# A change to a kernel

A Trainium2 kernel in raw Bass for eight cores. Each change is traced through the code before it is run; then its result is given, and at the end why.

## The inputs

From the reference program:

~~~python
D_MODEL = 1024
BATCH = 2
SEQ = 8192
DEPTH = 2
DEC_BATCH = 128
DEC_SEQ = 8
PAST_LEN = 16384
N_A_LAYERS = DEPTH // 2
N_B_LAYERS = DEPTH - N_A_LAYERS
HEAD_DIM = 64
N_HEADS = D_MODEL // HEAD_DIM
N_KV_HEADS = N_HEADS // 4
GROUP = N_HEADS // N_KV_HEADS
WINDOW = 128
Q_BLOCK = 128
ROPE_THETA = 500000.0
ROT_DIM = HEAD_DIM // 4
CONV_WIDTH = 3
D_FF = 2816
N_SUB = 3
EPS = 1e-6
NEG = -1e30
def setup_inputs(seed: int = 0) -> dict:
    key = jax.random.key(seed)
    ks = jax.random.split(key, 26)
    f32 = jnp.float32
    D = D_MODEL
    w_buf = min(WINDOW, PAST_LEN)
    def nrm(k, shape, scale):
        return jax.random.normal(k, shape, f32) * scale
    return {
        'x_prompt': nrm(ks[0], (BATCH, SEQ, D), 1.0),
        'x_sample': nrm(ks[1], (DEC_BATCH, DEC_SEQ, D), 1.0),
        'state_conv': nrm(ks[2], (N_A_LAYERS, DEC_BATCH, CONV_WIDTH - 1, D), 1.0),
        'cache_k_win': nrm(ks[3], (DEC_BATCH, w_buf, N_KV_HEADS, HEAD_DIM), 1.0),
        'cache_v_win': nrm(ks[4], (DEC_BATCH, w_buf, N_KV_HEADS, HEAD_DIM), 1.0),
        'c_prompt': nrm(ks[5], (BATCH, D), 1.0),
        'c_sample': nrm(ks[6], (DEC_BATCH, D), 1.0),
        'norm_g': 1.0 + nrm(ks[7], (DEPTH, N_SUB, D), 0.02),
        'w_ada': nrm(ks[8], (DEPTH, D, 3 * N_SUB * D), 0.5 * D ** -0.5),
        'b_ada': nrm(ks[9], (DEPTH, 3 * N_SUB * D), 0.02),
        'w_ffn_gate': nrm(ks[10], (DEPTH, 2, D, D_FF), D ** -0.5),
        'w_ffn_up': nrm(ks[11], (DEPTH, 2, D, D_FF), D ** -0.5),
        'w_ffn_down': nrm(ks[12], (DEPTH, 2, D_FF, D), D_FF ** -0.5),
        'conv_w_in': nrm(ks[13], (N_A_LAYERS, D, 3 * D), D ** -0.5),
        'conv_w': nrm(ks[14], (N_A_LAYERS, CONV_WIDTH, D), CONV_WIDTH ** -0.5),
        'conv_w_out': nrm(ks[15], (N_A_LAYERS, D, D), D ** -0.5),
        'kv_norm_g': 1.0 + nrm(ks[16], (D,), 0.02),
        'w_ada_kv': nrm(ks[17], (D, 2 * D), 0.5 * D ** -0.5),
        'b_ada_kv': nrm(ks[18], (2 * D,), 0.02),
        'w_k': nrm(ks[19], (D, N_KV_HEADS * HEAD_DIM), D ** -0.5),
        'w_v': nrm(ks[20], (D, N_KV_HEADS * HEAD_DIM), D ** -0.5),
        'attn_w_q': nrm(ks[21], (N_B_LAYERS, D, N_HEADS * HEAD_DIM), D ** -0.5),
        'attn_sinks': nrm(ks[22], (N_B_LAYERS, N_HEADS), 1.0),
        'attn_w_o': nrm(ks[23], (N_B_LAYERS, N_HEADS * HEAD_DIM, D), (N_HEADS * HEAD_DIM) ** -0.5),
        'final_norm_g': 1.0 + nrm(ks[24], (D,), 0.02),
    }
~~~

## The kernel

This version passes the check below. Parts that the changes do not touch are left out, as marked.

~~~python
import numpy as np
from contextlib import ExitStack
import concourse.bass as bass
import concourse.mybir as mybir
from concourse.bass_utils import run_bass_kernel_spmd
F32 = mybir.dt.float32
BF16 = mybir.dt.bfloat16
AF = mybir.ActivationFunctionType
ALU = mybir.AluOpType
D = 1024
DFF = 2816
NCORE = 8
T = 2306
SLOT = 12288
EPS = 1e-6
NEG = -1e30
NG0, KVG, FNG, BADA, CW, FLAG, SINK, SINKS, NSINK, NSINKS, NV = 0, 48, 56, 64, 224, 248, 249, 265, 269, 285, 269
MCOLS = 880
MUSED = 760
class Tile:
    def __init__(self, ti, c0, n, samp):
        self.ti, self.c0, self.n, self.samp = ti, c0, n, samp
        self.p0, self.pn = c0 + samp, n - samp
T0 = [Tile(0, 0, 258, 128)] + [Tile(1 + k, 258 + 512 * k, 512, 0) for k in range(4)]
T1 = [Tile(0, 0, 128, 128)] + T0[1:]
EARLY = [0, 1, 2, 3, 4]
LATE = [1, 2, 3, 4, 0]
TABLES = (54, 55)
SUBS = [(0, 0), (0, 1), (0, 2), "kv", (1, 0), (1, 1), (1, 2)]
MODSLOT = {(0, 0): 0, (0, 1): 1, (0, 2): 2, "kv": 0, (1, 0): 1, (1, 1): 2, (1, 2): 0, "final": 0}
BANKS = {"G": (0, 1), "U": (2, 3), "D": (4, 5, 6), "N": (7,), "S": (1, 2, 3, 4), "P": (0,)}
class Unit:
    def __init__(self, kind, t=None, i=0, part=None, norm=None, k=0):
        self.kind, self.t, self.i, self.part, self.norm, self.k = kind, t, i, part, norm, k
class Norm:
    def __init__(self, sub, no):
        self.sub, self.no, self.ab = sub, no, no % 2
def weave(lead, trail):
    out, n = [], len(lead)
    for a, u in enumerate(lead):
        out.append(u)
        out += trail[len(trail) * a // n:len(trail) * (a + 1) // n]
    return out
def make_order():
    parts, order = [], []
    later = {}
    clock = [0]
    ada_units = []
    def part(kind, **kw):
        p = dict(kind=kind, load=len(parts), **kw)
        parts.append(p)
        return p
    def ffn(layer, w, sizes, tiles, orders):
        f0 = 0
        out = []
        for F, o in zip(sizes, orders):
            out.append(part("ffn", layer=layer, which=w, f0=f0, F=F, tiles=[tiles[x] for x in o]))
            f0 += F
        return out
# ... lines 60 to 66 left out
    ao = part("attno", tiles=[T1[x] for x in LATE])
    f11 = ffn(1, 1, (4, 4, 2, 4, 4, 4), T1, [[1, 2, 0, 3, 4]] + [LATE] * 5)
    norms = {s: Norm(s, n) for n, s in enumerate(SUBS + ["final"])}
# ... lines 70 to 77 left out
    queue = []
    def squares(nm, t):
        out = []
        for j in range(8):
            out.append(Unit("sq", t, j, norm=nm))
            out[-1].pool = nm.sub not in ((1, 2), "final") and (nm.sub != (0, 0) or t.ti > 1)
            if j:
                out.append(Unit("nm", t, j - 1, norm=nm))
        return out + [Unit("nm", t, 7, norm=nm)]
    def to_h(nm, t):
        if nm.sub == "final":
            return [Unit("rs", t, norm=nm)], [Unit("yo", t, j, norm=nm) for j in range(8)]
        out = [Unit("hh", t, j, norm=nm) for j in range(8)] if t.pn else []
        return [Unit("rs", t, norm=nm)], out + ([Unit("hs", t, norm=nm)] if t.samp else [])
    def at(step, early, late):
        e, l = later.setdefault(step, ([], []))
        e += early
        l += late
    def adas(n):
        out = []
        for _ in range(min(n, len(queue))):
            u = queue.pop(0)
            out.append(u)
            if u.k + 2 < n_ada and u.k not in TABLES:
                out.append(Unit("aload", k=u.k + 2))
            if u.i == len(ada_of[u.norm.sub]) - 1 and u.norm.no:
                out.append(Unit("md", norm=u.norm))
        return out
    def emit(main, n_adas=0):
        early, late = later.pop(clock[0], ([], []))
        side = early + late + adas(n_adas)
        clock[0] += 1
        if not main:
            order.extend(side)
            return
        order.extend(weave(main, side))
    prev = []
    def normal(parts_, make, nxt, ada_rate, lag=2):
        nonlocal prev
        for pi, p in enumerate(parts_):
            for ti, t in enumerate(p["tiles"]):
                lead, trail = make(p, t)
                main = weave(lead, prev)
                if p["kind"] == "ffn" and p["layer"] == 1 and p["which"] == 0 and p["f0"] == 4 and ti == 2:
                    main.insert(0, Unit("mload"))
                if ti == 1 and 1 <= p["load"] and p["load"] + 1 < len(parts):
                    main.insert(len(main) // 2, Unit("load", part=parts[p["load"] + 1]))
                prev = trail
                if pi == len(parts_) - 1 and nxt:
                    hand_on(nxt, t, lag)
                emit(main, ada_rate(clock[0]))
    def hand_on(nxt, t, lag=2):
        tt = T1[t.ti] if nxt == "final" or (nxt != "kv" and nxt[0] == 1) else t
        at(clock[0] + lag, [], squares(norms[nxt], tt))
        a, b = to_h(norms[nxt], tt)
        at(clock[0] + lag + 1, a, b)
    def ffn_step(p, t):
        return [Unit("gu", t, f, p) for f in range(p["F"])], [Unit("dn", t, i, p) for i in range(8)]
    def conv_step(p, t):
        return [Unit("cina", t, 0, p), Unit("cinb", t, 0, p), Unit("cina", t, 1, p), Unit("cinb", t, 1, p)], [Unit("co", t, i, p) for i in range(8)]
    order.append(Unit("load", part=f00[0]))
    g = [ffn_step(f00[0], t) for t in T0]
    S = [squares(norms[0, 0], t) for t in T0]
    RH = [to_h(norms[0, 0], t) for t in T0]
    order.extend(S[0] + RH[0][0])
    order.extend(ada_of[0, 0][:8] + [Unit("aload", k=8), Unit("aload", k=9), Unit("md", norm=norms[0, 0])])
    order.extend(RH[0][1] + S[1] + RH[1][0])
    queue += ada_of[0, 0][8:] + ada_of[0, 1]
    order.extend(weave(g[0][0], RH[1][1]))
    order.extend(weave(g[1][0], S[2]) + [Unit("load", part=f00[1])] + adas(4))
    order.extend(weave(g[0][1], RH[2][0] + RH[2][1]))
    order.extend(weave(weave(g[2][0], g[1][1]), S[3] + RH[3][0] + RH[3][1]))
    order.extend(weave(weave(g[3][0], g[2][1]), S[4] + RH[4][0] + RH[4][1]))
    order.extend(weave(g[4][0], g[3][1]))
    prev = g[4][1]
    normal(f00[1:], ffn_step, (0, 1), lambda c: 1 if c % 2 == 0 else 0)
    queue += ada_of[0, 2]
    normal(cv, conv_step, (0, 2), lambda c: 1 if len(queue) else 0)
    order.append(Unit("cso"))
    queue += ada_of["kv"] + ada_of[1, 0]
    normal(f01[:-1], ffn_step, None, lambda c: 1 if len(queue) else 0)
    L = [ffn_step(f01[-1], T0[x]) for x in LATE]
    K = [[Unit("kk", T0[x], c, kv) for c in range(2)] + [Unit("vv", T0[x], b, kv) for b in range(4 if x else 2)] for x in LATE]
    F = [ffn_step(f10[0], T1[x]) for x in LATE]
    SS = [squares(norms["kv"], T0[x]) for x in LATE]
    RH = [to_h(norms["kv"], T0[x]) for x in LATE]
    H1 = [to_h(norms[1, 0], T1[x])[1] for x in LATE]
    order.extend(weave(L[0][0], prev))
    order.extend(weave(L[1][0], L[0][1] + [Unit("load", part=f10[0])]))
    order.extend(weave(weave(L[2][0], L[1][1]), SS[0] + RH[0][0]))
    order.extend(weave(weave(L[3][0], L[2][1]), RH[0][1] + SS[1]))
    order.extend(weave(K[0] + L[3][1], RH[1][0] + RH[1][1]))
    order.extend(weave(L[4][0], H1[0] + SS[2]))
    order.extend(weave(K[1] + weave(F[0][0], L[4][1]), RH[2][0] + RH[2][1] + H1[1]))
    order.extend(weave(K[2] + weave(F[1][0], F[0][1]), SS[3] + RH[3][0] + RH[3][1] + H1[2]))
    order.extend(weave(K[3] + weave(F[2][0], F[1][1]), SS[4] + RH[4][0] + RH[4][1] + H1[3]))
    order.extend(weave(K[4] + weave(F[3][0], F[2][1]), H1[4] + [Unit("load", part=f10[1])] + [Unit("aload", k=k + 2) for k in TABLES]))
    order.extend(weave(F[4][0], F[3][1]))
    prev = F[4][1]
    queue += ada_of[1, 1] + ada_of[1, 2]
    normal(f10[1:], ffn_step, (1, 1), lambda c: 1 if len(queue) else 0)
    def q_units(t, kcs):
        return [Unit("qq", t, 4 * kc + j, aq) for kc in kcs for j in range(4)]
    q0 = q_units(T1[1], (0,))
    emit(weave(q0, prev), 12)
    order.append(Unit("load", part=ao))
    prev = []
    stream = []
    def att(s):
        out = []
        for lag, stage in ((0, 0), (1, 1), (3, 2), (4, 3)):
            if 0 <= s - lag < len(stream):
                out.append(stream[s - lag][stage])
        return out
    phases = [(T1[1], 0), (T1[1], 1), (T1[2], 0), (T1[2], 1), (T1[0], 0), (T1[3], 1), (T1[3], 0), (T1[4], 1), (T1[4], 0)]
    for t, kc in phases:
        for k in range(4 if t.ti == 0 else 8):
            stream.append([Unit(x, t, k, part=ao, k=len(stream)) for x in ("as", "ar", "at", "av")])
            for u in stream[-1]:
                u.kc = kc
    own_q = {0: (1,), 2: (1,), 5: (0,), 7: (0,)}
    next_q = {1: (T1[2], (0,)), 3: (T1[0], (0, 1)), 4: (T1[3], (1,)), 6: (T1[4], (1,))}
    o_proj = {2: T1[1], 4: T1[2], 5: T1[0], 7: T1[3]}
    s = 0
    for pi, (t, kc) in enumerate(phases):
        n = 4 if t.ti == 0 else 8
        fill = {k: [] for k in range(n)}
        if pi in own_q:
            for k, u in enumerate(q_units(t, own_q[pi])):
                fill[k // 2].append(u)
        if pi in next_q:
            qs = q_units(*next_q[pi])
            for k, u in enumerate(qs):
                fill[k * n // len(qs)].append(u)
        if pi in o_proj:
            for k in range(8):
                fill[3 + k * (n - 3) // 8].append(Unit("oo", o_proj[pi], k, ao))
            hand_on((1, 2), o_proj[pi], 1)
        if pi == 7:
            fill[3].append(Unit("load", part=f11[0]))
        main = []
        for k in range(n):
            main += att(s) + fill[k]
            s += 1
        emit(main)
    for _ in range(4):
        order.extend(att(s))
        s += 1
    prev = [Unit("oo", T1[4], k, ao) for k in range(8)]
    hand_on((1, 2), T1[4], 1)
    normal(f11, ffn_step, "final", lambda c: 0)
    emit(prev)
    for _ in range(3):
        emit([])
    return order, parts, ada_of
def bank_use(u):
    if u.kind == "gu":
        return {"G": 1, "U": 1}
    if u.kind == "cina":
        return {"G": 1, "U": 2}
    if u.kind in ("dn", "co", "oo", "ada", "kk", "vv", "qq"):
        return {"D": 1}
    if u.kind == "as":
        return {"S": 2}
    if u.kind == "at":
        return {"P": 1}
    if u.kind == "av":
        return {"D": 1 if u.t.samp or u.i % 2 == 1 else 0}
    return {}
def build():
    nc = bass.Bass("TRN2", target_bir_lowering=False, dynamic_dma_scratch_size=4096)
    es = ExitStack()
    with es:
        def sem(name):
            return es.enter_context(nc.semaphore(name))
        def din(name, shape):
            return nc.dram_tensor(name, shape, F32, kind="ExternalInput").ap()
        def dout(name, shape):
            return nc.dram_tensor(name, shape, F32, kind="ExternalOutput").ap()
        xin = din("xin", [128, 8, T])
        cin = din("cin", [128, 8, 17])
# ... lines 259 to 283 left out
        def sb(name, shape, dt):
            return es.enter_context(nc.sbuf_tensor(name, shape, dt))
        X = sb("X", [128, 8, T], F32)
        Hb = sb("Hb", [128, 8, T], BF16)
        RING = [sb("ring%d" % i, [128, SLOT], BF16) for i in range(2)]
        ADAR = [sb("adar%d" % i, [128, 2048], BF16) for i in range(2)]
        MODALL = sb("MODALL", [128, 3, 24, 17], F32)
        MODS = [MODALL[:, i, :, :] for i in range(3)]
        MASKS = MODALL[:, :, :, :].rearrange("p s c b -> p (s c b)").bitcast(BF16)[:, 816:816 + MCOLS]
        SC = sb("SC", [128, 8, 17], BF16)
        Ab = [sb("Ab%d" % i, [128, 8, 17], F32) for i in range(2)]
        Gb = sb("Gb", [128, 8, 17], F32)
        VEC = sb("VEC", [128, NV + 20], F32)
        IDB = sb("IDB", [128, 128], BF16)
        ONES = sb("ONES", [128, 128], BF16)
        AB = [sb("ab%d" % i, [128, 4, 512], BF16) for i in range(2)]
        SG = [sb("sg%d" % i, [128, 512], F32) for i in range(2)]
        TMPA = sb("TMPA", [128, 1536], F32)
        TMP = [TMPA[:, 512 * i:512 * i + 512] for i in range(3)]
        RST = sb("RST", [128, 128], F32)
        SQ = [sb("sq%d" % i, [128, 512], BF16) for i in range(2)]
        STAT = sb("STAT", [128, 4, 6, 4], F32)
        PR = [sb("pr%d" % i, [128, 1024], BF16) for i in range(2)]
        KV = sb("KV", [128, 9220], BF16)
        RS = [sb("rs%d" % i, [128, 512], F32) for i in range(2)] + [PR[1][:, :].bitcast(F32)]
        KT = KV[:, 0:2 * T].rearrange("p (c t) -> p c t", c=2)
        V = KV[:, 2 * T:2 * T + 4608].rearrange("p (b d) -> p b d", b=18)
        KVF = KV[:, :].bitcast(F32)
        UB = [[KVF[:, (2 * jl + s) * 516:(2 * jl + s + 1) * 516] for s in range(2)] for jl in range(2)]
        CVB = [KVF[:, 2064 + 512 * i:2576 + 512 * i] for i in range(2)]
        SCS = KVF[:, 3088:3344].rearrange("p (j c) -> p j c", j=8)
        CSOS = KVF[:, 3344:3600].rearrange("p (j c) -> p j c", j=8)
        CSOP = KVF[:, 3600:3616].rearrange("p (j c) -> p j c", j=8)
        ZB = [PR[i][:, :].rearrange("p (c n) -> p c n", c=2) for i in range(2)]
        KO = PR[0][:, 0:512].bitcast(F32).rearrange("p (c n) -> p c n", c=2)
        VO = PR[0][:, 512:1024].bitcast(F32)
        PB = [ADAR[i // 2][:, i % 2 * 1024:i % 2 * 1024 + 1024].rearrange("p (i t k) -> p i t k", i=4, t=2) for i in range(4)]
        XB = X[:, :, :].rearrange("p a b -> p (a b)").bitcast(BF16).rearrange("p (a b) -> p a b", a=8)
        PT = [PR[i][:, :].rearrange("p (i q) -> p i q", i=8) for i in range(2)] + [XB[:, :, 256 + 128 * i:384 + 128 * i] for i in range(2)]
        QT = [AB[i] for i in range(2)]
        QZ = AB[0][:, :, :].rearrange("p a b -> p (a b)").rearrange("p (c b e j q) -> p c b e j q", c=2, b=16, e=2, j=4)
        bk = [es.enter_context(nc.psum_tensor("bk%d" % i, [128, 512], F32)) for i in range(8)]
        def bank(cls, n):
            return bk[d_bank[n] if cls == "D" else BANKS[cls][n % len(BANKS[cls])]]
        g_full, g_read = sem("g_full"), sem("g_read")
        u_full, u_read = sem("u_full"), sem("u_read")
        d_full, d_read = sem("d_full"), sem("d_read")
# ... lines 331 to 348 left out
        order, parts, ada_of = make_order()
        def s3(ap):
            return ap.rearrange("p (b i) -> p b i", b=16)
        def bc8(ap16):
            return ap16.unsqueeze(2).broadcast_to([128, 16, 8])
        def slot(part):
            return RING[part["load"] % 2]
        def ffn_w(part):
            s, n = slot(part), part["F"] * 128
            return (s[:, 0:8 * n].rearrange("p (k f) -> p k f", k=8), s[:, 8 * n:16 * n].rearrange("p (k f) -> p k f", k=8),
                    s[:, 16 * n:24 * n].rearrange("p (f d) -> p f d", f=part["F"]))
        def conv_w(part):
            s = slot(part)
            return [s[:, q * 2048:(q + 1) * 2048].rearrange("p (k f) -> p k f", k=8) for q in range(3)] + [s[:, 6144:8192].rearrange("p (c d) -> p c d", c=2)]
        def kv_w(part):
            s = slot(part)
            return s[:, 6144:8192].rearrange("p (k d) -> p k d", k=8), s[:, 8192:10240].rearrange("p (k d) -> p k d", k=8)
        def attn_w(part):
            s = slot(part)
            w = s[:, 0:8192].rearrange("p (k d) -> p k d", k=8)
            if part["kind"] == "attnq":
                return w, s[:, 8192:12288].rearrange("p (c b k) -> p c b k", c=2, b=16)
            return w, s[:, 8192:12288].rearrange("p (b d) -> p b d", b=16)
        def loads(part):
            s, kind = slot(part), part["kind"]
            if kind == "ffn":
                n = part["F"] * 3072
                src = wffn_d[part["layer"]][part["which"]][part["f0"] * 128 * 3072:(part["f0"] + part["F"]) * 128 * 3072].rearrange("(p f) -> p f", p=128)
                both = [(s[:, 6144:10240], wkv_d)] if "with_kv" in part else []
                return [(s[:, a * n // 3:(a + 1) * n // 3], src[:, a * n // 3:(a + 1) * n // 3]) for a in range(3)] + both
            if kind == "conv":
                return [(s[:, a:a + 4096], wconv_d[part["p"]][:, a:a + 4096]) for a in (0, 4096)]
            w, c = (wq_d, kct_d) if kind == "attnq" else (wo_d, vct_d)
            return [(s[:, 0:4096], w[:, 0:4096]), (s[:, 4096:8192], w[:, 4096:8192]), (s[:, 8192:12288], c)]
        ring_at, filled = {}, [0, 0]
        for p in parts:
            filled[p["load"] % 2] += 16 * len(loads(p))
            ring_at[p["load"]] = filled[p["load"] % 2]
        def ada_w(k):
            s = RING[1][:, k * 2048:(k + 1) * 2048] if k < 6 else ADAR[k % 2][:, :]
            return s.rearrange("p (k f) -> p k f", k=8)
        def rope_tab(u):
            return ADAR[u.tbl % 2][:, :].bitcast(F32).rearrange("p (a b) -> p a b", a=2)
        at = {"G": 0, "U": 0, "D": 0, "S": 0, "P": 0}
        n_ab = n_sg = n_h = n_hs = n_xs = n_tmp = n_sq = n_rs = n_k = n_q = n_kr = n_tap = n_y = n_hh = 0
        ab_of, ab_end, ab_uend = {}, {}, {}
        tmp_free, sg_free, rs_of, rs_free, sums_no = {}, {}, {}, {}, {}
        h_now, h_read, x_now, ada_d = {}, {}, {}, {}
        z_end, z_no = {}, {}
        sq_of, n_sq_by = {}, [0, 0]
        ab_md, mod_md = {}, {}
        qt_u = {0: 0, 1: 0}
        kv_tbl, q_tbl = {}, {}
        pt_free = {}
        part_end = {}
        d_bank, d_prev, d_last = {}, {}, {}
        first_s = [n for n, u in enumerate(order) if u.kind == "as"][0]
        last_oo = [n for n, u in enumerate(order) if u.kind == "oo"][-1]
        for t in T0:
            for j in range(8):
                x_now[t.ti, j] = (x_in[t.ti], 16)
        for place, u in enumerate(order):
            u.G, u.U, u.D, u.S, u.P = at["G"], at["U"], at["D"], at["S"], at["P"]
            for c, n in bank_use(u).items():
                at[c] += n
                if c == "D" and n:
                    b = BANKS["D"][1 + u.D % 2] if first_s <= place <= last_oo else BANKS["D"][u.D % 3]
                    d_bank[u.D], d_prev[u.D] = b, d_last.get(b)
                    d_last[b] = u.D
                if c == "S" and u.S == 0:
                    s4_free = d_last[BANKS["S"][3]] + 1
            ti = u.t.ti if u.t else None
            if u.part:
                part_end[u.part["load"]] = (at["U"], at["D"])
            if u.kind in ("gu", "cina", "kk", "vv", "qq"):
                u.h = dict(h_now[ti])
                h_read[ti] = (u_full, u.U + 1) if u.kind == "gu" else ((u_full, u.U + 2) if u.kind == "cina" else (d_full, u.D + 1))
            if u.kind == "gu":
                if u.i == 0:
                    ab_of[u.part["load"], ti] = n_ab
                    n_ab += 1
                u.ab = ab_of[u.part["load"], ti]
                ab_uend[u.ab] = u.U + 1
                u.abfree = ab_end.get(u.ab - 2, 0)
# ... lines 433 to 436 left out
            if u.kind == "dn":
                u.ab = ab_of[u.part["load"], ti]
                ab_end[u.ab] = u.D + 1
            if u.kind == "cina":
                if u.i == 0:
                    z_no[u.part["load"], ti] = len(z_no)
                u.z = z_no[u.part["load"], ti]
                if ti:
                    n_tap += 1
                u.tap = n_tap
                u_b = u.U + 1
            if u.kind == "cinb":
                u.U, u.z, u.tap = u_b - 1, z_no[u.part["load"], ti], n_tap
                ab_uend["z", u.z] = u.U + 2
                u.zfree = z_end.get(u.z - 2, 0)
            if u.kind == "co":
                u.z = z_no[u.part["load"], ti]
                z_end[u.z] = u.D + 1
            if u.kind in ("dn", "co", "oo"):
                u.xs_before = n_xs
                if u.t.samp:
                    n_xs += 1
                    u.xs = n_xs
                    x_now[ti, u.i] = (xs_done, n_xs)
                else:
                    x_now[ti, u.i] = (d_read, u.D + 1)
            if u.kind == "oo":
                h_read[ti] = (d_full, u.D + 1)
            if u.kind == "sq":
                if u.i == 0:
                    sums_no[u.norm.no, ti] = n_sq // 8
# ... lines 468 to 472 left out
            if u.kind == "nm":
                u.N = sums_no[u.norm.no, ti]
                u.no = 8 * u.N + u.i
            if u.kind == "rs":
                u.no = n_rs
                n_rs += 1
                if u.norm.sub == "kv":
                    u.rs = [1, 2, 3, 4, 0].index(ti) % 3
                else:
                    u.rs = n_rs % 2
                rs_of[u.norm.sub, ti] = (u.rs, u.no)
                u.free = rs_free.get(u.rs)
            if u.kind in ("hh", "hs", "yo"):
                u.rs, u.rsno = rs_of["kv" if u.norm.sub == (1, 0) else u.norm.sub, ti]
            if u.kind in ("hh", "hs"):
                u.hfree = h_read.get(ti)
                if u.kind == "hh":
# ... lines 490 to 492 left out
                    n_h += 1
                    rs_free[u.rs] = (tmp_full, n_hh)
                    tmp_free[u.tmp] = (h_done, n_h)
                else:
# ... lines 497 to 502 left out
                    u.no = n_hs
                    rs_free[u.rs] = tmp_free[u.tmp] = tmp_free[u.tmp + 1] = (hs_done, n_hs)
                h_now[ti] = {h_done: n_h if u.t.pn else 0, hs_done: n_hs if u.t.samp else 0}
                ab_md[u.norm.ab] = mod_md[MODSLOT[u.norm.sub]] = (n_h, n_hs)
                if u.norm.sub == (1, 0):
                    at_h = (n_h, n_hs)
            if u.kind == "yo":
                n_y += 1
                u.no = n_y
                rs_free[u.rs] = (y_full, n_y)
            if u.kind == "md":
                u.abfree = ab_md.get(u.norm.ab)
            if u.kind == "ada":
                ada_d[u.k] = u.D + 1
                u.modfree = mod_md.get(MODSLOT[u.norm.sub])
            if u.kind in ("kk", "qq"):
                u.tmp = n_tmp
                n_tmp += 2
                if u.kind == "kk":
                    n_k += 1
                    u.no = n_k
                else:
                    n_q += 1
                    u.no = n_q
                for x in range(2):
                    tmp_free[u.tmp + x] = (k_done, n_k) if u.kind == "kk" else (q_done, n_q)
            if u.kind == "kk" and u.i == 0:
                kv_tbl[ti] = len(kv_tbl)
            if u.kind == "kk":
                u.tbl = kv_tbl[ti]
            if u.kind == "qq":
                if ti not in q_tbl:
                    q_tbl[ti] = (len(q_tbl), n_q)
                u.tbl, u.tbl_q = q_tbl[ti]
                u.qfree = qt_u[u.i // 4 if ti else 0]
            if u.kind == "as":
                qt_u[u.kc if ti else 0] = u.S + 2
            if u.kind == "av":
                pt_free[u.k] = u.dend = u.D + 1
        sample_u = [u.S + 2 for u in order if u.kind == "as" and u.t.samp][-1]
        before_s = [(u.G, u.U) for u in order if u.kind == "as"][0]
        at_gate = [u.D + 1 for u in order if u.kind == "dn" and u.part["layer"] == 1 and u.part["which"] == 0][0]
        qn, q_seen = {}, 0
        for u in order:
            if u.kind == "qq":
                q_seen += 1
                qn[u.t.ti, u.i // 4] = q_seen
        ot_full = {}
        for u in order:
            if u.kind == "av":
                ot_full[u.t.ti] = u.dend
        s_last = [u.S + 2 for u in order if u.kind == "as"][-1]
        kk_last = [u for u in order if u.kind == "kk"][-1]
        qq_last = [u for u in order if u.kind == "qq"][-1]
        ada_last = [u.D + 1 for u in order if u.kind == "ada"][-1]
        sg_before_q = [u.U + 1 for u in order if u.kind == "gu" and u.part["layer"] == 1 and u.part["which"] == 0][-1]
        at_ab = [u.ab for u in order if u.kind == "dn" and u.part["layer"] == 1 and u.part["which"] == 0][-1]
        block = es.enter_context(nc.Block())
        @block.tensor
        def _(e):
            def take_g(n):
                if n >= 2:
                    e.wait_ge(g_read, n - 1)
                return bank("G", n)
            def take_u(n):
                if n >= 2:
                    e.wait_ge(u_read, n - 1)
                return bank("U", n)
            def take_d(n):
                if d_prev[n] is not None:
                    e.wait_ge(d_read, d_prev[n] + 1)
                return bank("D", n)
            def take_s(n):
                if n < 4:
                    e.wait_ge(u_read, before_s[1])
                    e.wait_ge(g_read, before_s[0])
                    e.wait_ge(d_read, s4_free)
                else:
                    e.wait_ge(s_read, n - 3)
                return bank("S", n)
            def mm8(out, w, mv):
                for kk in range(8):
                    ins = e.matmul(out, w(kk), mv(kk), start=kk == 0, stop=kk == 7)
                return ins
            def wait_h(u):
                for s, v in u.h.items():
                    if v:
                        e.wait_ge(s, v)
            def wait_ring(p):
                e.wait_ge(ring_in[p["load"] % 2], ring_at[p["load"]])
            e.wait_ge(ones_set, 1)
            started = set()
            for u in order:
                kind, t = u.kind, u.t
                if kind in ("gu", "cina", "kk", "qq") and u.part["load"] not in started:
                    started.add(u.part["load"])
                    wait_ring(u.part)
                if kind == "gu":
                    Wg, Wu, _ = ffn_w(u.part)
                    if u.i == 0:
                        wait_h(u)
                        if u.part["layer"] == 1 and u.part["which"] == 1 and u.part["f0"] == 0:
                            e.wait_ge(s_read, s_last)
                            e.wait_ge(pt_read, s_last // 2)
                    b = take_g(u.G)
                    mm8(b[:, :t.n], lambda kk: Wg[:, kk, u.i * 128:(u.i + 1) * 128], lambda kk: Hb[:, kk, t.c0:t.c0 + t.n]).then_inc(g_full, 1)
# ... lines 609 to 646 left out
                elif kind == "nm":
                    if u.i == 0 and u.N >= 1:
                        e.wait_ge(n_read, u.N)
                    e.wait_ge(*sq_of[u.no])
                    e.matmul(bank("N", 0)[:, :t.n], ONES[:, :], SQ[u.no % 2][:, :t.n], start=u.i == 0, stop=u.i == 7).then_inc(sq_used, 1)
                elif kind == "kk":
                    Wk, _ = kv_w(u.part)
                    if u.i == 0:
                        wait_h(u)
                    b = take_d(u.D)
                    mm8(b[:, :t.n], lambda kk: Wk[:, kk, u.i * 128:(u.i + 1) * 128], lambda kk: Hb[:, kk, t.c0:t.c0 + t.n]).then_inc(d_full, 1)
                elif kind == "vv":
                    Wv = kv_w(u.part)[1]
                    c0 = t.c0 + 128 * u.i if t.ti else (0, 130)[u.i]
                    b = take_d(u.D)
                    mm8(b[:, 0:256], lambda kk: Hb[:, kk, c0:c0 + 128], lambda kk: Wv[:, kk, :]).then_inc(d_full, 1)
                elif kind == "qq":
                    Wq, _ = attn_w(u.part)
                    wait_h(u)
                    b = take_d(u.D)
                    mm8(b[:, :t.n], lambda kk: Wq[:, kk, u.i * 128:(u.i + 1) * 128], lambda kk: Hb[:, kk, t.c0:t.c0 + t.n]).then_inc(d_full, 1)
                elif kind == "as":
                    bs = [take_s(u.S), take_s(u.S + 1)]
                    if u.k == 0:
                        e.wait_ge(k_done, kk_last.no)
                        e.wait_ge(masks_in, 16)
                        e.wait_ge(idb_in, 16)
                    if t.samp:
                        KC = attn_w(parts[u.part["load"] - 1])[1]
                        e.wait_ge(q_done, qn[t.ti, 1])
                        for i in range(4):
                            bb, b_ = bs[i // 2][:, (i % 2) * 256:(i % 2) * 256 + 256], 4 * u.i + i
                            m = MASKS[:, 384:384 + 2 * (248 - 8 * b_)].rearrange("p (t k) -> p t k", t=2)[:, :, 0:128]
                            e.matmul(bb.rearrange("p (t k) -> p t k", t=2), IDB[:, :], m, start=i % 2 == 0, stop=False)
                            for kc in range(2):
                                qz = QZ[:, kc, b_, :, :, :].rearrange("p e j q -> p (e j q)")
                                e.matmul(bb[kc * 64:(kc + 1) * 64, 0:128], qz, KC[:, kc, b_, :], start=False, stop=False)
                                ins = e.matmul(bb[kc * 64:(kc + 1) * 64, 128:256], qz, KT[:, kc, 0:128], start=False, stop=i % 2 == 1)
                            if i % 2 == 1:
                                ins.then_inc(s_full, 1)
                    else:
                        e.wait_ge(q_done, qn[t.ti, u.kc])
                        blk, jj = u.i // 2, u.i % 2
                        k0 = t.c0 + 128 * blk - 128
                        if t.ti == 1 and blk == 0:
                            m = MASKS[:, 0:512].rearrange("p (t k) -> p t k", t=2)[:, :, 0:128]
                        else:
                            m = MASKS[:, 128:384].rearrange("p (t k) -> p t k", t=2)
                        for e_ in range(2):
                            e.matmul(bs[e_][:, :].rearrange("p (j t k) -> p j t k", j=2, t=2), IDB[:, :], m.unsqueeze(1).broadcast_to([128, 2, 2, 128]), start=True, stop=False)
                        for x in range(4):
                            j2, e_ = x // 2, x % 2
                            ins = e.matmul(bs[e_][:, j2 * 256:(j2 + 1) * 256], QT[u.kc][e_ * 64:(e_ + 1) * 64, 2 * jj + j2, 128 * blk:128 * blk + 128],
                                           KT[e_ * 64:(e_ + 1) * 64, u.kc, k0:k0 + 256], start=False, stop=j2 == 1)
                            if j2 == 1:
                                ins.then_inc(s_full, 1)
                elif kind == "at":
                    e.wait_ge(p_done, u.k + 1)
                    if u.k:
# ... lines 706 to 711 left out
                elif kind == "av":
                    if not t.samp and u.i % 2 == 0:
                        continue
                    e.wait_ge(pt_read, u.k + 1)
                    if t.samp:
# ... lines 717 to 719 left out
                        VC = attn_w(u.part)[1]
                        for i in range(4):
                            for kc in range(2):
                                for e_ in range(2):
                                    g = 2 * kc + e_
                                    r = slice(kc * 64 + e_ * 32, kc * 64 + e_ * 32 + 32)
                                    o = b[e_ * 64:(e_ + 1) * 64, i * 64 + kc * 32:i * 64 + kc * 32 + 32]
                                    pt = PT[u.k % 4].rearrange("p (t i) q -> p t i q", t=2)
                                    e.matmul(o, VC[:, 4 * u.i + i, g * 64:(g + 1) * 64], pt[:, 0, i, r], start=True, stop=False)
                                    ins = e.matmul(o, V[:, 0, g * 64:(g + 1) * 64], pt[:, 1, i, r], start=False, stop=True)
                        ins.then_inc(d_full, 1)
                    else:
# ... lines 732 to 749 left out
        def _(e):
# ... lines 751 to 753 left out
            for u in order:
# ... lines 755 to 776 left out
                elif kind == "rs":
                    e.wait_ge(sq_used, 8 * (u.no + 1))
                    if u.free:
                        e.wait_ge(*u.free)
                    e.activation(out=RS[u.rs][:, :t.n], in_=bank("N", 0)[:, :t.n], func=AF.Ln, bias=EPS, scale=1.0 / D).then_inc(n_read, 1)
                    e.wait_ge(n_read, u.no + 1)
                    e.activation(out=RS[u.rs][:, :t.n], in_=RS[u.rs][:, :t.n], func=AF.Exp, scale=-0.5).then_inc(rs_full, 1)
                elif kind == "hh":
                    e.wait_ge(tmp_full, u.tmp_no + 1)
                    if u.hfree:
                        e.wait_ge(*u.hfree)
                    e.activation(out=Hb[:, u.i, t.p0:t.p0 + t.pn], in_=TMP[u.tmp % 3][:, :t.pn], func=AF.Identity,
                                 bias=MODS[MODSLOT[u.norm.sub]][:, u.i, 0:1], scale=Ab[u.norm.ab][:, u.i, 0:1]).then_inc(h_done, 1)
                elif kind == "as":
                    e.wait_ge(max_done, u.k + 1)
                    if u.k == 0:
# ... lines 793 to 802 left out
                    e.activation(out=st[:, 4, :], in_=st[:, 2, :], func=AF.Exp).then_inc(exp_done, 1)
                elif kind == "at":
                    e.wait_ge(pt_full, u.k + 1)
                    if u.k == 0:
# ... lines 807 to 811 left out
        def _(e):
            st = 0
            def settle():
                e.wait_ge(dve_step, st)
            def tmp_ready(n):
                if n >= 3:
                    e.wait_ge(*tmp_free[n - 3])
            def resid(u, gp, gs):
# ... lines 820 to 822 left out
                b = bank("D", u.D)
                if not t.samp:
                    e.scalar_tensor_tensor(out=xs, in0=b[:, :t.n], scalar=gp, in1=xs, op0=ALU.mult, op1=ALU.add).then_inc(d_read, 1)
                    return
                if u.xs > 1:
                    e.wait_ge(xs_done, u.xs - 1)
                ins = e.tensor_tensor(out=s3(RST[:, :]), in0=s3(b[:, 0:128]), in1=bc8(gs), op=ALU.mult)
                if t.pn:
                    ins.then_inc(dve_step, 1)
                    nonlocal st
                    st += 1
                    e.scalar_tensor_tensor(out=X[:, u.i, t.p0:t.p0 + t.pn], in0=b[:, 128:t.n], scalar=gp, in1=X[:, u.i, t.p0:t.p0 + t.pn], op0=ALU.mult, op1=ALU.add).then_inc(d_read, 1)
                    settle()
                else:
                    ins.then_inc(d_read, 1)
                    e.wait_ge(d_read, u.D + 1)
                e.tensor_tensor(out=X[:, u.i, 0:128], in0=X[:, u.i, 0:128], in1=RST[:, :], op=ALU.add).then_inc(xs_done, 1)
            e.memset(ONES[:, :], 1.0).then_inc(ones_set, 1)
            e.wait_ge(vec_in, 16)
            e.tensor_scalar(out=VEC[:, NSINK:NSINK + 20], in0=VEC[:, SINK:SINK + 20], scalar1=-1.0, scalar2=None, op0=ALU.mult).then_inc(dve_step, 1)
            st += 1
            settle()
            gb_set = 0
            for u in order:
                kind, t = u.kind, u.t
                if kind == "ada":
                    ms = MODS[MODSLOT[u.norm.sub]]
                    b0 = BADA + 2 * u.k
                    e.wait_ge(d_full, u.D + 1)
                    if u.i == 0 and u.modfree:
                        e.wait_ge(h_done, u.modfree[0])
                        e.wait_ge(hs_done, u.modfree[1])
                    e.tensor_tensor(out=ms[:, 2 * u.i:2 * u.i + 2, :], in0=bank("D", u.D)[:, 0:34].rearrange("p (c s) -> p c s", c=2),
                                    in1=VEC[:, b0:b0 + 2].unsqueeze(2).broadcast_to([128, 2, 17]), op=ALU.add).then_inc(d_read, 1)
                elif kind == "md":
                    n, ms = u.norm, MODS[MODSLOT[u.norm.sub]]
                    if n.sub == "kv":
                        ng = VEC[:, KVG:KVG + 8]
                    else:
                        ng = VEC[:, NG0 + (n.sub[0] * 3 + n.sub[1]) * 8:NG0 + (n.sub[0] * 3 + n.sub[1]) * 8 + 8]
                    if u.abfree:
                        e.wait_ge(h_done, u.abfree[0])
# ... lines 865 to 872 left out
                elif kind == "hh":
                    e.wait_ge(rs_full, u.rsno + 1)
                    tmp_ready(u.tmp)
                    w = TMP[u.tmp % 3]
                    e.tensor_tensor(out=w[:, :t.pn], in0=X[:, u.i, t.p0:t.p0 + t.pn], in1=RS[u.rs][:, t.samp:t.n], op=ALU.mult).then_inc(tmp_full, 1)
                elif kind == "hs":
                    e.wait_ge(rs_full, u.rsno + 1)
# ... lines 880 to 884 left out
                    hb = Hb[:, :, 0:128].rearrange("p j (b i) -> p j b i", b=16)
                    e.tensor_tensor(out=w, in0=X[:, :, 0:128], in1=RS[u.rs][:, 0:128].unsqueeze(1).broadcast_to([128, 8, 128]), op=ALU.mult).then_inc(dve_step, 1)
                    st += 1
                    settle()
# ... lines 889 to 894 left out
                elif kind == "yo":
                    e.wait_ge(rs_full, u.rsno + 1)
                    xs = X[:, u.i, t.c0:t.c0 + t.n]
                    e.scalar_tensor_tensor(out=xs, in0=xs, scalar=VEC[:, FNG + u.i:FNG + u.i + 1], in1=RS[u.rs][:, :t.n], op0=ALU.mult, op1=ALU.mult).then_inc(y_full, 1)
                elif kind == "gu":
                    if u.i == 0:
                        e.wait_ge(d_full, u.abfree)
                        if u.part["which"] == 1 and u.part["layer"] == 1:
                            e.wait_ge(s_full, s_last)
                    e.wait_ge(u_full, u.U + 1)
                    e.wait_ge(g_read, u.G + 1)
                    e.tensor_tensor(out=AB[u.ab % 2][:, u.i, :t.n], in0=SG[u.sg % 2][:, :t.n], in1=bank("U", u.U)[:, :t.n], op=ALU.mult).then_inc(u_read, 1)
# ... lines 907 to 989 left out
                    e.tensor_tensor(out=zb[:, u.i, :t.n], in0=cv[:, :t.n], in1=bank("U", u.U + 1)[:, :t.n], op=ALU.mult).then_inc(u_read, 1)
# ... lines 991 to 1024 left out
                        e.tensor_reduce(out=sk[:, 0, 2 * x:2 * x + 2], in_=bank("S", u.S + x)[:, :].rearrange("p (i k) -> p i k", i=2), axis=mybir.AxisListType.X, op=ALU.max, negate=True).then_inc(dve_step, 1)
# ... lines 1026 to 1039 left out
                elif kind == "av":
# ... lines 1041 to 1044 left out
                    elif u.i % 2 == 1:
                        e.wait_ge(d_full, u.dend)
                        c0 = t.c0 + 128 * (u.i // 2)
                        e.tensor_copy(out=Hb[:, 4 * u.kc:4 * u.kc + 4, c0:c0 + 128], in_=bank("D", u.D)[:, :].rearrange("p (c q) -> p c q", c=4)).then_inc(d_read, 1)
        @block.gpsimd
        def _(e):
            def load(p):
                for (o, i) in loads(p):
                    e.dma_start(out=o, in_=i).then_inc(ring_in[p["load"] % 2], 16)
            for k in range(8):
                e.dma_start(out=ada_w(k), in_=wada_d[k].rearrange("p (k f) -> p k f", k=8)).then_inc(head_in[k] if k < 6 else ada_in[k % 2], 16)
            n_rot = 0
            for u in order:
                kind, t = u.kind, u.t
                if kind == "load":
# ... lines 1060 to 1062 left out
                    elif k >= 2:
                        e.wait_ge(u_full, part_end[k - 2][0])
                        e.wait_ge(d_full, part_end[k - 2][1])
                        if parts[k - 2]["kind"] == "attnq":
                            e.wait_ge(s_full, sample_u)
                    load(u.part)
                    if k == 1:
# ... lines 1070 to 1133 left out
            def x_load(t):
                e.dma_start(out=X[:, :, t.c0:t.c0 + t.n], in_=xin[:, :, t.c0:t.c0 + t.n]).then_inc(x_in[t.ti], 16)
# ... lines 1136 to 1186 left out
_NC = [None]
def _rope_tables(pos):
# ... lines 1189 to 1193 left out
    C = np.ones((64, n), np.float32)
    S = np.zeros((64, n), np.float32)
# ... lines 1196 to 1200 left out
def kernel(x_prompt, x_sample, state_conv, cache_k_win, cache_v_win, c_prompt, c_sample,
# ... lines 1202 to 1210 left out
    def fm(v):
        v = f(v)
        lead = v.shape[:-1]
        return np.moveaxis(v.reshape(lead + (8, 128)), -1, 0)
    def rows(w):
        return f(w).reshape(-1, 128, w.shape[-1]).transpose(1, 0, 2)
    def flat(a):
        return np.ascontiguousarray(a).reshape(128, -1)
# ... lines 1219 to 1229 left out
    for kc in range(2):
# ... lines 1231 to 1264 left out
    for c in range(NCORE):
# ... lines 1266 to 1274 left out
        pos = np.concatenate([np.tile(16384 + np.arange(8), 16), np.arange(s0 - 130, s0 + 2048)]).astype(np.int64)
# ... lines 1276 to 1282 left out
        m.update(xin=np.ascontiguousarray(xin.reshape(T, 8, 128).transpose(2, 1, 0)),
                 cin=np.ascontiguousarray(cin.reshape(17, 8, 128).transpose(2, 1, 0)),
                 scin=np.ascontiguousarray(scin.reshape(32, 8, 128).transpose(2, 1, 0)),
                 kcache=np.ascontiguousarray(kc_.reshape(16, 128, 256)), vcache=np.ascontiguousarray(vc_.reshape(16, 128, 256)),
                 kct=flat(kc_.reshape(16, 128, 2, 2, 64).transpose(3, 4, 2, 0, 1)),
                 vct=flat(vc_.reshape(16, 128, 256).transpose(1, 0, 2)),
# ... lines 1289 to 1292 left out
    R = res.results
    def tokens(a):
        return a.transpose(2, 1, 0).reshape(a.shape[2], -1)
# ... lines 1296 to 1305 left out
    return tuple(np.ascontiguousarray(o.astype(np.float32)) for o in outs)
~~~

## The check

Each version is built for the chip and then run in the instruction-level simulator with its race detector on. The run must end, and the outputs must be finite and agree with the reference within bounds. A version can fail by a data race, a semaphore race, a deadlock, NaN or inf, wrong values, a read of memory that it has not written, or a refusal by the build. The simulator fills memory that was never written with NaN and refuses most reads of bytes that still belong to an earlier tile.

## Change 1, to the kernel above

~~~diff
--- before.py
+++ after.py
@@ -183,46 +183,39 @@
     order.append(Unit("load", part=ao))
     prev = []
     stream = []
-    def att(s):
-        out = []
-        for lag, stage in ((0, 0), (1, 1), (3, 2), (4, 3)):
-            if 0 <= s - lag < len(stream):
-                out.append(stream[s - lag][stage])
-        return out
     phases = [(T1[1], 0), (T1[1], 1), (T1[2], 0), (T1[2], 1), (T1[0], 0), (T1[3], 1), (T1[3], 0), (T1[4], 1), (T1[4], 0)]
     for t, kc in phases:
         for k in range(4 if t.ti == 0 else 8):
-            stream.append([Unit(x, t, k, part=ao, k=len(stream)) for x in ("as", "ar", "at", "av")])
+            stream.append([Unit(x, t, k, part=ao, k=len(stream)) for x in ("ss", "as", "ar", "at", "av")])
             for u in stream[-1]:
                 u.kc = kc
-    own_q = {0: (1,), 2: (1,), 5: (0,), 7: (0,)}
-    next_q = {1: (T1[2], (0,)), 3: (T1[0], (0, 1)), 4: (T1[3], (1,)), 6: (T1[4], (1,))}
-    o_proj = {2: T1[1], 4: T1[2], 5: T1[0], 7: T1[3]}
-    s = 0
-    for pi, (t, kc) in enumerate(phases):
-        n = 4 if t.ti == 0 else 8
-        fill = {k: [] for k in range(n)}
-        if pi in own_q:
-            for k, u in enumerate(q_units(t, own_q[pi])):
-                fill[k // 2].append(u)
-        if pi in next_q:
-            qs = q_units(*next_q[pi])
-            for k, u in enumerate(qs):
-                fill[k * n // len(qs)].append(u)
-        if pi in o_proj:
-            for k in range(8):
-                fill[3 + k * (n - 3) // 8].append(Unit("oo", o_proj[pi], k, ao))
-            hand_on((1, 2), o_proj[pi], 1)
-        if pi == 7:
-            fill[3].append(Unit("load", part=f11[0]))
-        main = []
-        for k in range(n):
-            main += att(s) + fill[k]
-            s += 1
-        emit(main)
-    for _ in range(4):
-        order.extend(att(s))
-        s += 1
+    def att(s):
+        return [stream[s - lag][stage] for lag, stage in ((-1, 0), (0, 1), (1, 2), (3, 3), (4, 4)) if 0 <= s - lag < len(stream)]
+    fill = {s: [] for s in range(len(stream) + 4)}
+    def put(units, places):
+        for u, s in zip(units, places):
+            fill[s].append(u)
+    put(q_units(T1[1], (1,)), (0, 1, 3, 4))
+    put(q_units(T1[2], (0,)), (7, 9, 11, 13))
+    put(q_units(T1[2], (1,)), (15, 17, 19, 21))
+    put(q_units(T1[0], (0, 1)), (23, 23, 25, 25, 27, 27, 29, 29))
+    put(q_units(T1[3], (1,)), (31, 32, 32, 33))
+    put(q_units(T1[3], (0,)), (35, 37, 39, 41))
+    put(q_units(T1[4], (1,)), (43, 45, 47, 49))
+    put(q_units(T1[4], (0,)), (51, 53, 55, 57))
+    put([Unit("oo", T1[1], k, ao) for k in range(8)], (20, 22, 24, 26, 28, 30, 34, 34))
+    put([Unit("oo", T1[2], k, ao) for k in range(8)], (36, 38, 40, 42, 44, 46, 48, 50))
+    put([Unit("oo", T1[0], k, ao) for k in range(8)], (52, 52, 52, 52, 54, 54, 54, 54))
+    put([Unit("oo", T1[3], k, ao) for k in range(8)], (56, 58, 59, 60, 61, 62, 63, 64))
+    fill[59].append(Unit("load", part=f11[0]))
+    for x, sq_at, h_at in ((1, 36, 44), (2, 52, 60), (0, 60, 64), (3, 66, 71)):
+        sq, (rs, h) = squares(norms[1, 2], T1[x]), to_h(norms[1, 2], T1[x])
+        w = {1: 8, 2: 8, 0: 4, 3: 5}[x]
+        put(sq, [sq_at + k * w // 16 for k in range(16)])
+        put(rs + h, [h_at + (k * 8 // 9 if x in (1, 2) else 0) for k in range(9)])
+    order.append(stream[0][0])
+    for s in range(len(stream) + 4):
+        order.extend(att(s) + fill[s])
     prev = [Unit("oo", T1[4], k, ao) for k in range(8)]
     hand_on((1, 2), T1[4], 1)
     normal(f11, ffn_step, "final", lambda c: 0)
@@ -230,6 +223,19 @@
     for _ in range(3):
         emit([])
     return order, parts, ada_of
+def behind_maxima(order):
+    out, held, on = [], [], False
+    last = [n for n, u in enumerate(order) if u.kind == "as"][-1]
+    for n, u in enumerate(order):
+        on = u.kind == "ss" or on and n < last
+        if on and u.kind in ("qq", "oo"):
+            held.append(u)
+            continue
+        out.append(u)
+        if u.kind == "as":
+            out += held
+            held = []
+    return out
 def bank_use(u):
     if u.kind == "gu":
         return {"G": 1, "U": 1}
@@ -237,7 +243,7 @@
         return {"G": 1, "U": 2}
     if u.kind in ("dn", "co", "oo", "ada", "kk", "vv", "qq"):
         return {"D": 1}
-    if u.kind == "as":
+    if u.kind == "ss":
         return {"S": 2}
     if u.kind == "at":
         return {"P": 1}
@@ -400,9 +406,9 @@
         qt_u = {0: 0, 1: 0}
         kv_tbl, q_tbl = {}, {}
         pt_free = {}
-        part_end = {}
+        part_end, s_of = {}, {}
         d_bank, d_prev, d_last = {}, {}, {}
-        first_s = [n for n, u in enumerate(order) if u.kind == "as"][0]
+        first_s = [n for n, u in enumerate(order) if u.kind == "ss"][0]
         last_oo = [n for n, u in enumerate(order) if u.kind == "oo"][-1]
         for t in T0:
             for j in range(8):
@@ -535,12 +541,15 @@
                     q_tbl[ti] = (len(q_tbl), n_q)
                 u.tbl, u.tbl_q = q_tbl[ti]
                 u.qfree = qt_u[u.i // 4 if ti else 0]
+            if u.kind == "ss":
+                s_of[u.k] = u.S
+                qt_u[u.kc if ti else 0] = u.S + 2
             if u.kind == "as":
-                qt_u[u.kc if ti else 0] = u.S + 2
+                u.S = s_of[u.k]
             if u.kind == "av":
                 pt_free[u.k] = u.dend = u.D + 1
-        sample_u = [u.S + 2 for u in order if u.kind == "as" and u.t.samp][-1]
-        before_s = [(u.G, u.U) for u in order if u.kind == "as"][0]
+        sample_u = [u.S + 2 for u in order if u.kind == "ss" and u.t.samp][-1]
+        before_s = [(u.G, u.U) for u in order if u.kind == "ss"][0]
         at_gate = [u.D + 1 for u in order if u.kind == "dn" and u.part["layer"] == 1 and u.part["which"] == 0][0]
         qn, q_seen = {}, 0
         for u in order:
@@ -551,7 +560,7 @@
         for u in order:
             if u.kind == "av":
                 ot_full[u.t.ti] = u.dend
-        s_last = [u.S + 2 for u in order if u.kind == "as"][-1]
+        s_last = [u.S + 2 for u in order if u.kind == "ss"][-1]
         kk_last = [u for u in order if u.kind == "kk"][-1]
         qq_last = [u for u in order if u.kind == "qq"][-1]
         ada_last = [u.D + 1 for u in order if u.kind == "ada"][-1]
@@ -665,7 +674,7 @@
                     wait_h(u)
                     b = take_d(u.D)
                     mm8(b[:, :t.n], lambda kk: Wq[:, kk, u.i * 128:(u.i + 1) * 128], lambda kk: Hb[:, kk, t.c0:t.c0 + t.n]).then_inc(d_full, 1)
-                elif kind == "as":
+                elif kind == "ss":
                     bs = [take_s(u.S), take_s(u.S + 1)]
                     if u.k == 0:
                         e.wait_ge(k_done, kk_last.no)
@@ -843,7 +852,7 @@
             st += 1
             settle()
             gb_set = 0
-            for u in order:
+            for u in behind_maxima(order):
                 kind, t = u.kind, u.t
                 if kind == "ada":
                     ms = MODS[MODSLOT[u.norm.sub]]
~~~

### Trace

1. Hunks in order.
 - Hunk 1 (`make_order`): the attention phases no longer call `emit`. A five-stage `stream` ("ss", "as", "ar", "at", "av") is emitted with lags -1, 0, 1, 3, 4. The "qq", "oo", "sq", "nm", "rs", "hh", "hs" and load units are placed by step in `fill`.
 - Hunk 2: `behind_maxima` holds "qq" and "oo" until the next "as".
 - Hunk 3: `bank_use` charges the S banks to "ss".
 - Hunk 4: `s_of` and `first_s`.
 - Hunk 5: "ss" sets `s_of` and `qt_u`; "as" takes `u.S` back; `sample_u` and `before_s` move to "ss".
 - Hunk 6: `s_last` moves to "ss".
 - Hunk 7: the tensor queue issues the score matmuls at "ss".
 - Hunk 8: the vector queue walks `behind_maxima(order)`.

2. Stream length: the phases have 8, 8, 8, 8, 4, 8, 8, 8, 8 units, so 68. `fill` has keys 0 to 71. The largest placement is 71 (`h_at` for tile 3), and sq of tile 3 spans 66 + 15*5//16 = 70. No index falls outside.

3. S banks: `s_of[u.k] = u.S` is set at "ss" and read at "as" of the same k. "ss"(0) is appended before the loop, and "ss"(s+1) precedes "as"(s) in `att(s)`, so the key exists. `take_s(n)` waits for `s_read` of n-3. "ss"(s+1) uses n = 2s+2 and 2s+3, which need the reads of pair s-1, and "as"(s-1) is one step earlier on every queue. The one-step lead closes against four banks.

4. Does `behind_maxima` disorder `d_read`? The D users here are "qq", "oo" and "av". `fill[s]` units are held until "as"(s+1), which comes before "av"(s-3) of step s+1, and after "av"(s-4) of step s. The first step, step 36 and step 66 all give the same sequence. D order holds. The last held units are flushed at "as"(65).

5. Does a held "oo" fall behind a square that needs it? Tile 1's last "oo" is at 34 and its squares start at 36. Tile 2: 50 against 52. Tile 0: 54 against 60. Tile 3: 64 against 66. Each "oo" is flushed one step later, so the order survives.

6. Does a held "qq" block an "hh" over TMP? Steps 45, 47, 49 and 51 each have a "qq" followed by one "hh". With "qq" at TMP numbers n and n+1, that "hh" is n+2 and waits for `tmp_free[n-1]`, older than the "qq". The next "hh", n+3, waits on the "qq", which was flushed at the next "as" before it. No cycle here.

7. Removed calls: what else did `emit(main)` do in the phases? It runs `early, late = later.pop(clock[0], ([], []))` and `clock[0] += 1`. So it also emitted work queued by earlier `hand_on` calls. The question is whether `later` still held entries on entry to attention.

8. `normal(f10[1:], ffn_step, (1, 1), ...)` uses lag 2. `hand_on` puts squares at clock+2 and `to_h` at clock+3. Let the last tile of the last part be emitted at clock c. Its squares are at c+2, its h at c+3. The fourth tile, at clock c-1, has squares at c+1 and h ("rs" first) at c+2.

9. After that, `emit(weave(q0, prev), 12)` pops c+1 only: squares of the fourth tile, and "rs" and h of the third. Before the change, phase 0 popped c+2 and phase 1 popped c+3. After it nothing pops them until `normal(f11, ...)`, behind the whole stream. So the (1,1) "rs" of the fourth tile, and everything of the last tile, now follow attention in `order`. The omitted lines lie elsewhere in `make_order`; none stands between the q0 emit and the stream.

10. Effect on `n_read`. Let the fourth tile's (1,1) sum be number k. On entry to the stream, k+1 sums have been queued, but only "rs" numbers 0 to k-1, so `n_read` can reach k and no more. Its sum k lies finished in bank N, with its "rs" far behind.

11. The next sum in `order` is (1,2) tile 1. Its 16 units sit at 36 + x*8//16: sq0 and sq1 at 36, "nm" 0 (index 2) at 37. It has N = k+1, and the tensor queue runs `if u.i == 0 and u.N >= 1: e.wait_ge(n_read, u.N)`, so it waits for n_read >= k+1.

12. Who supplies that increment? The printed increment is on the "rs" `Ln` activation of the scalar queue. The next "rs" in `order` is (1,2) tile 1's own, at step 44. Its data wait, `sq_used >= 8*(k+1)`, is already met by sum k, but it must be reached in the scalar queue.

13. Can the scalar queue reach step 44? It must pass "as"(38) to "as"(44), each with `e.wait_ge(max_done, u.k + 1)`. Those maxima need score matmuls. "ss"(38) is in `att(37)`, before `fill[37]`, so it is issued. "ss"(39) is in `att(38)`, after "nm" 0 on the tensor queue. The tensor queue is stopped at "nm" 0; the Trainium skill's PSUM page has matmuls start and complete in program order, and a wait on that stream holds what follows it. So "ss"(39) is not issued, the vector queue has no scores for k = 39, and the scalar queue cannot get past "as"(39).

14. The cycle: tensor "nm" at step 37 needs "rs" at step 44 on scalar; scalar needs maxima 39; vector needs "ss"(39); tensor is stuck before it. ScalarE and VectorE queues are strict FIFO by the skill's TensorE page, so none passes ahead. No data or timing matters.

15. Later consequences, if it did not stop: queries of tiles 4 and 0 would use the older (1,0) rows of `Hb`, and (1,1) "hh" of tile 4 would write `Hb` beside its "oo" reads. These lie behind the stall; the tile 4 and tile 0 queries read stale but written data.

16. Weighing: the reordering on the vector queue and the S renumbering close. The lost `later.pop` for clocks c+2 and c+3 leaves `n_read` one short at step 37, on every schedule. The stall precedes the wrong values and the possible `Hb` race. The forecast is a deadlock.

Verdict before the run: it deadlocks (chance of passing: 4 in 100).

### Result

The version failed with a data race.

~~~text
RaceCondition: Single-core race (core 0)
WRITE(Hb) without proper synchronization with prior op READ(Hb) which is PE instruction #11387, but this WRITE is only synchronized with PE instructions through #11386.
Prior Instruction I-13925 :  PE Matmult out=[dt.float32@bk6_set:[[512, 128], [1, 512]]] in=[dt.bfloat16@Hb_set+770:[[18448, 128], [1, 512]], dt.bfloat16@ring0_set+896:[[12288, 128], [1, 128]]] start_tensor_calc=True stop_tensor_calc=False tile_size=(128, 128) tile_position=(0, 0) 
Current Instruction I-28339 : DVE TensorCopy out=[dt.bfloat16@Hb_set+770:[[18448, 128], [2306, 4], [1, 128]]] in=[dt.float32@bk5_set:[[512, 128], [1, 512]]]  update:S[d_read]++1
~~~

## Trying a fix

The PE read is #11387: column 770 is tile 2 and ring0 column 896 is 7*128, so it opens query unit "qq" 7. The DVE write is the "av" copy of tile 2, kc 0, block 0. Its stream number 17 falls in `att(21)`, before `fill[21]`, where `put(q_units(T1[2], (1,)), (15, 17, 19, 21))` places that query. `u.dend` covers only #11386, so attention output may overwrite the normalised rows first. The last query must stand at step 20 or earlier. Tile 3 repeats this at 41 ("av" 37), tile 4 at 57 ("av" 53). Steps 7 to 14 of the trace hold too: `later` keeps two clocks of (1,1) work. It must be drained before step 37, ahead of each step's held queries.

~~~diff
--- before.py
+++ after.py
@@ -193,4 +193,10 @@
         return [stream[s - lag][stage] for lag, stage in ((-1, 0), (0, 1), (1, 2), (3, 3), (4, 4)) if 0 <= s - lag < len(stream)]
     fill = {s: [] for s in range(len(stream) + 4)}
+    for s0 in (0, 8):
+        early, late = later.pop(clock[0], ([], []))
+        clock[0] += 1
+        side = early + late
+        for k, u in enumerate(side):
+            fill[s0 + k * 8 // len(side)].append(u)
     def put(units, places):
         for u, s in zip(units, places):
@@ -198,10 +204,10 @@
     put(q_units(T1[1], (1,)), (0, 1, 3, 4))
     put(q_units(T1[2], (0,)), (7, 9, 11, 13))
-    put(q_units(T1[2], (1,)), (15, 17, 19, 21))
+    put(q_units(T1[2], (1,)), (15, 17, 19, 20))
     put(q_units(T1[0], (0, 1)), (23, 23, 25, 25, 27, 27, 29, 29))
     put(q_units(T1[3], (1,)), (31, 32, 32, 33))
-    put(q_units(T1[3], (0,)), (35, 37, 39, 41))
+    put(q_units(T1[3], (0,)), (35, 37, 39, 40))
     put(q_units(T1[4], (1,)), (43, 45, 47, 49))
-    put(q_units(T1[4], (0,)), (51, 53, 55, 57))
+    put(q_units(T1[4], (0,)), (51, 53, 55, 56))
     put([Unit("oo", T1[1], k, ao) for k in range(8)], (20, 22, 24, 26, 28, 30, 34, 34))
     put([Unit("oo", T1[2], k, ao) for k in range(8)], (36, 38, 40, 42, 44, 46, 48, 50))
~~~

Each last query now precedes the first "av" of its tile, so that unit's `d_full` count covers the Hb reads. The two drained clocks put tile 4 rows and tile 0 squares in steps 0 to 7, and the tile 0 norm at 8 and 12. They stand ahead of held "qq" units, so TMP waits look backwards. The main risk is a left-out buffer rule, likely for "hs" or the pool squares, under the new order. Chance of passing: 77 in 100.

The patched version passed the check.

The run confirms that both hunks together pass, though not on a chip; neither was tested alone, and the deadlock was never run. The patch cures both faults. It gives up one step of distance for three queries and keeps the rest of the change. "Before step 37" is too late a bound: tile 0's queries start at step 23. The try's "first "av"" is right only for the first one that writes `Hb`: on tiles 1 to 4 the even-numbered "av" units issue nothing, and tile 2's unit 16 stands in `att(20)`, ahead of the query in `fill[20]`. Which tiles the drained clocks hold rests on left-out lines. The printed code shows no further place to mend.

## Why change 1 failed

The rule comes from the message and the code: attention output replaces h in `Hb` in place, so, with the waits as printed, every query of a tile must be issued ahead of that tile's first "av" that writes `Hb`. PE program order and the copy's wait on `d_full` then order the two. Before the change, `fill[k // 2].append(u)` kept it so. A chip could be harmed: the projection can multiply attention output in place of h.

The second rule: work parked in `later` must be emitted before what reads its result, here before the next sum and tile 0's queries. The removed `emit(main)` calls did that.

The trace in hindsight. No step compared the new "qq" places with the "av" write of the same `Hb` tile. Step 5 compared "oo" with squares and step 6 compared "qq" with TMP only. Before the change, tile 2's kc-1 queries stood at steps 16, 16, 17, 17; setting the new places beside stream number plus lag shows the collision.

Step 15 mentioned an `Hb` race, but another one, of late "hh" writes against "oo". Step 16 ranked the stall first, although step 21 comes before its step 37. Step 15 is also wrong that its consequences all lie behind the stall: `put(q_units(T1[0], (0, 1)), ...)` places tile 0's queries at steps 23 to 29, so their stale reads of `Hb` come first, and step 16's "The stall precedes the wrong values" does not hold for tile 0.

Steps 7 to 9 are right by the printed code that entries of `later` were lost. The deadlock of steps 10 to 14 follows from that code but was not run, because the race is met earlier. The patched version emits those units in steps 0 to 12, and its pass agrees with steps 7 to 9 without testing that hunk alone.

To carry over. When a schedule is rewritten as hand-set step numbers, and a buffer is overwritten in place by a later stage, compare each reader's step with the first overwrite's step (stream number plus lag), including the order within one step.
